# A change to a kernel

A Trainium2 kernel in Tile. Each change is traced through the code before it is run; then its result is given, and at the end why.

## The inputs

From the reference program:

~~~python
D_MODEL = 1024
BATCH = 1
SEQ = 512
DEPTH = 2
CTX_LEN = 256
GRID_W = 64
Q_BLOCK = 128
ROPE_THETA = 10000.0
EPS = 1e-6
F_GROUPS = 4
F_GROUP_DIM = 128
F_WIDTH = F_GROUPS * F_GROUP_DIM
MLA_HEADS = 8
MLA_Q_RANK = 256
MLA_KV_RANK = 256
MLA_NOPE_DIM = 64
MLA_ROPE_DIM = 32
MLA_QK_DIM = MLA_NOPE_DIM + MLA_ROPE_DIM
MLA_V_DIM = 64
MLA_WIDTH = MLA_HEADS * MLA_V_DIM
GQA_HEADS = 8
GQA_KV_HEADS = 2
GQA_GROUP = GQA_HEADS // GQA_KV_HEADS
GQA_HEAD_DIM = 64
GQA_WIDTH = GQA_HEADS * GQA_HEAD_DIM
GQA_KV_WIDTH = GQA_KV_HEADS * GQA_HEAD_DIM
N_BRANCHES = 3
D_FF = 4 * D_MODEL
N_MOD = 6
KV_COLS = MLA_KV_RANK + MLA_ROPE_DIM + 2 * GQA_KV_WIDTH
KV_SPLITS = (MLA_KV_RANK, MLA_KV_RANK + MLA_ROPE_DIM, MLA_KV_RANK + MLA_ROPE_DIM + GQA_KV_WIDTH)
REST_SPLITS = (F_WIDTH, F_WIDTH + MLA_Q_RANK, F_WIDTH + MLA_Q_RANK + GQA_WIDTH)
IN_COLS = KV_COLS + F_WIDTH + MLA_Q_RANK + GQA_WIDTH + N_BRANCHES * D_MODEL
kernel_name = "hybrid_fourier_mla_gqa_dit_prefix"
def setup_inputs(seed: int = 0) -> dict:
    key = jax.random.key(seed)
    ks = iter(jax.random.split(key, 32))
    def nrm(shape, scale):
        return jax.random.normal(next(ks), shape, jnp.float32) * scale
    def gain(shape):
        return 1.0 + nrm(shape, 0.02)
    L, D = DEPTH, D_MODEL
    beta = (8.0 * DEPTH) ** -0.25
    return {
        "x": nrm((BATCH, SEQ, D), 1.0),
        "c": nrm((BATCH, D), 1.0),
        "ctx": nrm((BATCH, CTX_LEN, D), 1.0),
        "c_ctx": nrm((D,), 1.0),
        "w_ada": nrm((L, D, N_MOD * D), 0.5 * D ** -0.5),
        "b_ada": nrm((L, N_MOD * D), 0.01),
        "w_in": nrm((L, D, IN_COLS), D ** -0.5),
        "b_gate": nrm((L, N_BRANCHES * D), 0.01),
        "mla_q_g": gain((L, MLA_Q_RANK)),
        "mla_kv_g": gain((L, MLA_KV_RANK)),
        "w_uq": nrm((L, MLA_Q_RANK, MLA_HEADS * MLA_QK_DIM), MLA_Q_RANK ** -0.5),
        "w_uk": nrm((L, MLA_KV_RANK, MLA_HEADS * MLA_NOPE_DIM), MLA_KV_RANK ** -0.5),
        "w_uv": nrm((L, MLA_KV_RANK, MLA_HEADS * MLA_V_DIM), MLA_KV_RANK ** -0.5),
        "gqa_q_g": gain((L, GQA_HEAD_DIM)),
        "gqa_k_g": gain((L, GQA_HEAD_DIM)),
        "w_fo": nrm((L, F_WIDTH, D), F_WIDTH ** -0.5),
        "w_mo": nrm((L, MLA_WIDTH, D), MLA_WIDTH ** -0.5),
        "w_go": nrm((L, GQA_WIDTH, D), GQA_WIDTH ** -0.5),
        "w_o": nrm((L, D, D), beta * D ** -0.5),
        "ln1_g": gain((L, D)),
        "ln1_b": nrm((L, D), 0.02),
        "w1": nrm((L, D, D_FF), D ** -0.5),
        "w2": nrm((L, D_FF, D), beta * D_FF ** -0.5),
        "ln2_g": gain((L, D)),
        "ln2_b": nrm((L, D), 0.02),
    }
def setup_inputs(seed=0):
    import zlib
    import numpy as np
    out = dict(_drawn_inputs(seed))
    spreads = {}
    factors = {'ctx': 8.0,
     'c_ctx': 5.103,
     'b_ada': 6.855,
     'b_gate': 8.0,
     'mla_q_g': 8.0,
     'mla_kv_g': 8.0,
     'w_uq': 8.0,
     'w_uk': 8.0,
     'w_uv': 2.696,
     'gqa_q_g': 8.0,
     'gqa_k_g': 8.0,
     'w_go': 2.734}
    for name, (base, spread) in spreads.items():
        noise = np.random.default_rng([zlib.crc32(name.encode()), seed]).standard_normal(out[name].shape)
        drawn = base * np.exp(spread * noise) if base else spread * noise
        out[name] = __import__('jax').numpy.asarray(drawn.astype(out[name].dtype))
    for name, factor in factors.items():
        out[name] = (out[name] * factor).astype(out[name].dtype)
    return out
~~~

## The kernel

This version passes the check below. Parts that the changes do not touch are left out, as marked.

~~~python
import itertools
import math
from contextlib import ExitStack
import numpy as np
import concourse.bass as bass
import concourse.tile as tile
from concourse import mybir
F32 = mybir.dt.float32
F32R = mybir.dt.float32r
AF = mybir.ActivationFunctionType
ALU = mybir.AluOpType
AXX = mybir.AxisListType.X
# ... lines 13 to 15 left out
D = 1024
SEQ = 512
# ... lines 18 to 25 left out
OFF_F, OFF_CQ, OFF_QG, OFF_GATE = 544, 1056, 1312, 1824
NGRP = 8
def shape_tables():
# ... lines 29 to 34 left out
    rows = np.repeat(np.arange(SEQ // 64), 64).astype(np.float32)
# ... lines 36 to 74 left out
class Act:
    def __init__(self, *parts):
        self.parts = [p if isinstance(p, list) else [(0, p.shape[1], p)] for p in parts]
    def at(self, part, k, sl=slice(None)):
        for k0, k1, t in self.parts[part]:
            if k0 <= k < k1:
                return t[:, k - k0, sl]
    def cols(self, part, sl):
        return [(k0, k1, t[:, :, sl]) for k0, k1, t in self.parts[part]]
class Build:
    def __init__(self, tc, A):
        self.tc, self.nc, self.A = tc, tc.nc, A
        self.es = ExitStack()
# ... lines 88 to 90 left out
    def pool(self, es, name, bufs=1, space=None, side=None):
        kw = {}
        if space is not None:
            kw["space"] = space
        if side is not None:
            kw["side"] = side
        if space is not DRAM:
            kw["reuse_waits"] = "tile"
        return es.enter_context(self.tc.tile_pool(name=name, bufs=bufs, **kw))
    def t(self, pool, shape, tag, dt=F32, bufs=None):
        self.n += 1
        kw = {} if bufs is None else {"bufs": bufs}
        return pool.tile(list(shape), dt, tag=tag, name=f"{tag}_{self.n}", **kw)
    def raw(self, pieces, shape):
        r = self.t(self.wp, shape, "raw", bufs=3)
        for sl, v in pieces:
            self.nc.sync.dma_start(r[sl], v)
        return r
    def split(self, src, shape):
        nc = self.nc
        hi = self.t(self.wp, shape, "wh", F32R, bufs=self.NW)
        lo = self.t(self.wp, shape, "wl", F32R, bufs=self.NW)
        nc.scalar.copy(hi, src)
        nc.vector.tensor_sub(lo, src, hi.bitcast(F32))
        return hi, lo
    def split_to(self, hi, lo, src):
        self.nc.scalar.copy(hi, src)
        self.nc.vector.tensor_sub(lo, src, hi.bitcast(F32))
    def chain(self, out, terms):
        n = len(terms)
        for i, (l, r) in enumerate(terms):
            self.nc.tensor.matmul(out, l, r, start=(i == 0), stop=(i == n - 1))
    def bank(self):
        return self.t(self.ps, [128, 512], "one", bufs=4)
    def two(self):
        return self.t(self.ps, [128, 2, 512], "two", bufs=2)
    def w(self, name, l):
        return self.A[name][l].rearrange("(k p) n -> p k n", p=128)
    def unitsA(self, view, c0, nchunk, K=8):
        for g in range(0, nchunk, 2):
            us = [tuple(self.t(self.wp, [128, K, 128], x, F32R, bufs=self.NW) for x in ("wh", "wl")) for _ in range(2)]
            for q in range(2):
                ks = slice(q * K // 2, (q + 1) * K // 2)
                r = self.raw([(slice(None), view[:, ks, c0 + g * 128:c0 + (g + 2) * 128])], [128, K // 2, 256])
                for u in range(2):
# ... lines 136 to 141 stand in the diff
        out = []
        for g in range(0, nk, kper):
            n = min(kper, nk - g)
            pieces = []
            c = 0
            for a, b in colpieces:
                pieces.append(((slice(None), slice(None), slice(c, c + b - a)), view[:, k0 + g:k0 + g + n, a:b]))
                c += b - a
            r = self.raw(pieces, [128, n, ncol])
            hi, lo = self.split(r, [128, n, ncol])
            out += [(hi[:, k], lo[:, k]) for k in range(n)]
        return out
    def termsA(self, unit, act, sl=slice(None), K=8):
        hi, lo = unit
        ts = []
        for k in range(K):
            ts += [(hi[:, k, :], act.at(0, k, sl)), (hi[:, k, :], act.at(1, k, sl)), (lo[:, k, :], act.at(0, k, sl))]
        return ts
    def termsB(self, lh, units, cols=slice(None)):
        ts = []
        for k, (hi, lo) in enumerate(units):
            a, b = lh(k)
            ts += [(a, hi[:, cols]), (a, lo[:, cols]), (b, hi[:, cols])]
        return ts
    def rstd(self, ms, n):
# ... lines 167 to 179 stand in the diff
        return mv[:, 0:1], rs
    def neg_mean(self, mu, rs):
        nb = self.t(self.sm, [128, 1], "nb", bufs=2)
        self.nc.vector.scalar_tensor_tensor(nb, mu, -1.0, rs, op0=ALU.mult, op1=ALU.mult)
        return nb
    def modulate(self, x, pool, cols, act, sl, quick):
        nc = self.nc
        mu, rs = self.ln_stats(x)
        nb = self.neg_mean(mu, rs)
        yield
        xn = self.t(pool, [128, D], "xn", bufs=2)
        nc.scalar.activation(xn, x, AF.Identity, bias=nb, scale=rs)
        yield
        ps = self.two()
# ... lines 194 to 196 left out
        for j in range(8):
            src = ps[:, j // 4, (j % 4) * 128:(j % 4 + 1) * 128]
            if quick and j % 2:
                nc.vector.tensor_scalar(h[:, j], src, cols[:, 0, j:j + 1], cols[:, 1, j:j + 1], op0=ALU.mult, op1=ALU.add)
            else:
                nc.scalar.activation(h[:, j], src, AF.Identity, bias=cols[:, 1, j:j + 1], scale=cols[:, 0, j:j + 1])
        yield
        for (k0, k1, hi), (_, _, lo) in zip(act.cols(0, sl), act.cols(1, sl)):
            if quick and k1 - k0 == 8:
                for a in (0, 4):
                    nc.scalar.copy(hi[:, a:a + 4], h[:, a:a + 4])
                    nc.vector.tensor_sub(lo[:, a:a + 4], h[:, a:a + 4], hi[:, a:a + 4].bitcast(F32))
# ... lines 209 to 217 stand in the diff
                i += 1
# ... lines 219 to 224 stand in the diff
        nc.sync.dma_start(cc[:, 0, :], A["c"][0].rearrange("(k p) -> p k", p=128))
        nc.scalar.dma_start(cc[:, 1, :], A["c_ctx"].rearrange("(k p) -> p k", p=128))
        th = self.t(self.sm, [128, 2, 8], "th", bufs=1)
        nc.scalar.activation(th, cc, AF.Tanh, scale=0.5)
        s = self.t(self.sm, [128, 2, 8], "silu", bufs=1)
        nc.vector.scalar_tensor_tensor(s, th, 1.0, cc, op0=ALU.add, op1=ALU.mult)
        nc.vector.tensor_scalar_mul(s, s, 0.5)
        self.s = s
    def mod_start(self, pool):
        nc, A = self.nc, self.A
        view = self.w("w_ada", 0)
        ws = {}
        for g in range(4):
            for q in (0, 3, 1, 2):
                w = ws[q, g] = self.t(pool, [128, 2, 512], "ada", bufs=8)
                nc.sync.dma_start(w, view[:, 2 * g:2 * g + 2, q * 512:(q + 1) * 512])
        acc = [self.t(pool, [128, 512], f"macc{s}", bufs=1) for s in range(2)]
        bc = self.t(pool, [128, 16], "bc")
        nc.scalar.dma_start(bc, A["b_ada"][0, 0:2048].rearrange("(k p) -> p k", p=128))
        ps = [self.bank() for _ in range(3)]
        for g in range(4):
            for q in (0, 3, 1, 2):
                w = ws[q, g]
                for e in range(2):
# ... lines 249 to 252 left out
                    for s in range(2):
                        sc = self.s[:, s, k:k + 1]
                        if k == 0:
                            nc.vector.tensor_scalar_mul(acc[s], w[:, e, :], sc)
                        else:
                            nc.vector.scalar_tensor_tensor(acc[s], w[:, e, :], sc, acc[s], op0=ALU.mult, op1=ALU.add)
        pc = self.bank()
# ... lines 260 to 265 left out
        for s in range(2):
            for j in range(4):
                nc.tensor.matmul(cols[:, s, 12 + j:13 + j], acc[s][:, j * 128:(j + 1) * 128], self.onef, start=True, stop=True)
        for s in range(2):
            dst = self.mc[0][0][s]
            nc.vector.tensor_add(dst[:, 1, :], cols[:, s, 0:8], bc[:, 0:8])
            nc.vector.scalar_tensor_tensor(dst[:, 0, :], cols[:, s, 8:16], 1.0, bc[:, 8:16], op0=ALU.add, op1=ALU.add)
    def mod_chunk(self, l, q, streams, pool):
# ... lines 274 to 281 stand in the diff
                for s in range(streams):
                    sc = self.s[:, s, 2 * g + k:2 * g + k + 1]
                    if g == 0 and k == 0:
                        nc.vector.tensor_scalar_mul(acc[s], r[:, k, :], sc)
                    else:
# ... lines 287 to 297 stand in the diff
    def mod_chunks(self, l, qs, pool):
        for q, streams in qs:
            yield from self.mod_chunk(l, q, streams, pool)
    def load_cols(self, l, sub, s):
        nc = self.nc
        o = 3 * sub * D
        dst = self.mc[l][sub][s]
        m = self.mods[l][s]
        nc.sync.dma_start(dst[:, 1, :], m[o:o + D].rearrange("(k p) -> p k", p=128))
        nc.sync.dma_start(dst[:, 0, :], m[o + D:o + 2 * D].rearrange("(k p) -> p k", p=128))
        nc.vector.tensor_scalar_add(dst[:, 0, :], dst[:, 0, :], 1.0)
    def cfg(self, l):
        self.l = l
        if l == 0:
            self.T, self.NB, self.NH, self.NT = TALL, 384, 2, 6
        else:
            self.T, self.NB, self.NH, self.NT = SEQ, 512, 1, 4
        self.TPH = self.NB // 128
    def block(self, shape, dt=F32R, small=False):
        return self.t(self.hbB if small else self.hbA, shape, "hbB" if small else "hbA", dt)
    def where(self, i):
        h, o = divmod(i, self.TPH)
        return h, slice(o * 128, (o + 1) * 128)
    def halves(self):
        return [(h, slice(h * self.NB, (h + 1) * self.NB)) for h in range(self.NH)]
    def tile_list(self):
        return list(range(self.NT)) + ([4, 5] if self.l else [])
    def xrow(self, l, i):
# ... lines 326 to 332 stand in the diff
            fp = self.pool(es, f"f{l}", side="right")
            cd = self.t(fp, [128, 2, 256], "cd", F32R)
            cs = self.t(fp, [128, 2, 2, 4, 258], "cs", F32R)
            if l == 0:
                cc = self.t(fp, [128, 2, 2, 2, 256], "cc", F32R)
            def tables():
                r = self.raw([(slice(None), A["dft_d"])], [128, 256])
                self.split_to(cd[:, 0], cd[:, 1], r)
                for x in range(2):
                    for v in range(2):
                        r = self.raw([(slice(None), A["dft_s"][:, x, 2 * v:2 * v + 2])], [128, 2, 258])
                        self.split_to(cs[:, 0, x, 2 * v:2 * v + 2], cs[:, 1, x, 2 * v:2 * v + 2], r)
                if l == 0:
                    r = self.raw([(slice(None), A["dft_c"])], [128, 2, 2, 256])
                    self.split_to(cc[:, 0], cc[:, 1], r)
            def group(g):
# ... lines 349 to 356 stand in the diff
                yield
                ab = self.block([128, 2, NT, 256], small=True)
                for i in range(0, NT, 2):
                    ps = self.bank().rearrange("p (a b) -> p a b", a=2)
                    for e in range(2):
                        s = slice((i + e) * 128, (i + e + 1) * 128)
                        self.chain(ps[:, e, :], [(u[:, 0, s], cd[:, 0]), (u[:, 0, s], cd[:, 1]), (u[:, 1, s], cd[:, 0])])
                    self.split_to(ab[:, 0, i:i + 2, :], ab[:, 1, i:i + 2, :], ps)
                yield
                pa, pb = self.bank(), self.bank()
                for v, p in ((1, pb), (0, pa)):
# ... lines 368 to 371 left out
                    self.chain(p[:, :258], ts)
# ... lines 373 to 377 left out
                if l == 0:
                    p = self.bank()
# ... lines 380 to 384 left out
                    self.chain(p[:, :256], ts)
                    nc.scalar.copy(f[:, 512:768], p[:, :256])
                nc.sync.dma_start(self.oT[l][0][g], f)
            self.skew(4, group, newest=True)
    def small_proj(self, l, hT, es_mla, es_gqa):
        nc, A = self.nc, self.A
        T, NT = self.T, self.NT
        mp = self.pool(es_mla, f"mla{l}", side="right")
        gp = self.pool(es_gqa, f"gqa{l}", side="right")
# ... lines 394 to 398 left out
        QG = [self.block([128, 8, 384] if l == 0 else [128, 4, 512], small=True) for _ in range(2)]
        self.qgv = (lambda h, i: QG[i // 3][:, h, (i % 3) * 128:(i % 3 + 1) * 128]) if l == 0 else (lambda h, i: QG[h // 4][:, h % 4, i * 128:(i + 1) * 128])
        view = self.w("w_in", l)
        with ExitStack() as es:
            tp = self.pool(es, f"sp{l}")
            def rope_tables(nm, scale):
                rt = self.raw([(slice(None), A["rope_g"])], [128, 2, 6, 64])
                tab = self.t(tp, [128, 2, 6, 64], "tab")
                gr = self.t(tp, [128, 64], "gr", bufs=1)
                nc.sync.dma_start(gr, A[nm][l].partition_broadcast(128))
                if scale != 1.0:
                    nc.vector.tensor_scalar_mul(gr, gr, scale)
                gb = lambda a, b: gr[:, a:b].unsqueeze(1).to_broadcast([128, 6, b - a])
                nc.vector.tensor_tensor(tab[:, 0], rt[:, 0], gb(0, 64), op=ALU.mult)
                nc.vector.tensor_tensor(tab[:, 1, :, 0:32], rt[:, 1, :, 0:32], gb(32, 64), op=ALU.mult)
                nc.vector.tensor_tensor(tab[:, 1, :, 32:64], rt[:, 1, :, 32:64], gb(0, 32), op=ALU.mult)
# ... lines 415 to 509 left out
            def queries(g):
                def f(units, tab, i):
                    ps = proj(units, i, 256)
                    psv = ps[:, :256].rearrange("p (h d) -> p h d", h=4)
                    sq = self.t(tp, [128, 4, 64], "qb", bufs=1)
# ... lines 515 to 542 left out
            ):
                if tabs:
                    tab = rope_tables(*tabs)
                units = self.unitsB(view, 0, 8, cols)
                for i in tiles:
                    nxt = f(units, tab if f is not ckv else None, i)
# ... lines 549 to 554 left out
    def gates(self, l, hT, tp):
        nc, A = self.nc, self.A
# ... lines 557 to 569 left out
        for j, unit, h, sl in order():
# ... lines 571 to 577 left out
        for _ in mods:
# ... lines 579 to 586 left out
        for _ in a:
            pass
    def score_steps(self, hd):
        nc = self.nc
        qf, kf, rs, col = hd["qf"], hd["kf"], hd["rs"], hd["col"]
# ... lines 592 to 610 left out
    def value_steps(self, hd):
        nc = self.nc
        vf, dst = hd["vf"], hd["dst"]
        st = {}
# ... lines 615 to 617 left out
                nc.tensor.transpose(pt[:, i * 128:(i + 1) * 128], hd["ex"][:, i, tt * 128:(tt + 1) * 128], self.ident)
# ... lines 619 to 650 left out
        T = [lambda t=t: tr(t) for t in range(6)]
# ... lines 652 to 656 left out
    def branch_out(self, l, pool, b):
        nc = self.nc
        NB = self.NB
        view = self.w("w_go" if b else "w_fo", l)
        def rows(sl):
# ... lines 662 to 673 left out
        nxt = weights(0)
        store = lambda: None
        for h, sl in self.halves():
            o = rows(sl)
            for j in range(8):
# ... lines 679 to 685 left out
                for k in range(4):
                    for n, (p, q) in enumerate(((0, 0), (0, 1), (1, 0))):
                        nc.tensor.matmul(ps[:, :NB], w[:, p, k], o[:, k, q], start=(k == 0 and n == 0), stop=(k == 3 and n == 2))
                    if k == 1 and (j < 7 or h < self.NH - 1):
                        nxt = weights((j + 1) % 8)
# ... lines 691 to 706 left out
    def run_heads(self, heads, fill, then=None):
# ... lines 708 to 711 left out
        for n in range(len(heads) + 1):
# ... lines 713 to 715 left out
            T, V = self.value_steps(prev) if prev else ([], [])
            T, V, S = T[::-1], V[::-1], S[::-1]
            pop = lambda q: q.pop()() if q else None
# ... lines 719 to 736 left out
    def normalise(self, l, branch, grp, rs, pairs):
        nc = self.nc
        NT, T = self.NT, self.T
# ... lines 740 to 761 left out
    def gqa_heads(self, l):
        NT = self.NT
# ... lines 764 to 776 left out
    def head(self, l, branch, grp, g, qf, kf, vf, prep):
        if g == 0:
            self.grp_state = {"rs": self.t(self.sm, [128, self.NT, 4], "rsum", bufs=2), "pairs": [None, None]}
        st = self.grp_state
# ... lines 781 to 787 left out
    def mla_weights(self, l):
        nc, A = self.nc, self.A
# ... lines 790 to 794 left out
        def weights(p):
            raw = self.t(self.wp, [128, 2, 3, 128], "raw", bufs=3)
# ... lines 797 to 804 left out
    def mla(self, l, ap, fill):
        nc, A = self.nc, self.A
        T, NT, NB = self.T, self.NT, self.NB
        with ExitStack() as es:
            xp = self.pool(es, f"mx{l}", side="right")
            tq = self.t(xp, [128, 2, T], "tq")
            nc.sync.dma_start(tq, A["tq"][:, :, :T])
            kb = [self.t(xp, [128, 2, TALL], f"kb{e}", F32R) for e in range(2)]
            for e in range(2):
                r = slice(64, 128) if e == 0 else slice(0, 64)
                nc.vector.tensor_copy(kb[e][r], self.kr4[r].bitcast(F32))
            V = [self.block([128, 6, 4, 2, 64], small=(l == 1 and g == 1)) for g in range(2)]
            uv, ws, weights = self.uvw
            uv = [(uv[0][:, k], uv[1][:, k]) for k in range(2)]
            for tt in range(6):
                s = slice(tt * 128, (tt + 1) * 128)
                ps = self.bank()
                self.chain(ps, self.termsB(lambda k: (self.ckvT[:, k, 0, s], self.ckvT[:, k, 1, s]), uv))
                for g in range(2):
                    src = ps[:, g * 256:(g + 1) * 256].rearrange("p (h d) -> p h d", h=4)
                    self.split_to(V[g][:, tt, :, 0, :], V[g][:, tt, :, 1, :], src)
            heads = []
            qbs = {}
            def prep(h):
                e = h % 2
                wh, wl = ws[h // 2]
                if e == 0:
                    qbs[h // 2] = self.block([128, 2, 2, T], small=True)
                    for th in range(2):
                        s = slice(th * 384, (th + 1) * 384)
                        ps = self.bank()
# ... lines 836 to 838 left out
                        self.chain(ps[:, :384], ts)
                        for f in range(2):
                            r = slice(f * 64, (f + 1) * 64)
                            self.split_to(kb[f][r, 0, s], kb[f][r, 1, s], ps[r, :384])
                qb = qbs[h // 2]
                for hf, s in self.halves():
                    ps = self.bank()
# ... lines 846 to 848 left out
                    self.chain(ps[:, :NB], ts)
                    qs = self.t(ap, [128, NB], "ot", bufs=2)
                    nc.vector.tensor_tensor(qs, ps[:, :NB], tq[:, e, s], op=ALU.mult)
                    self.split_to(qb[:, e, 0, s], qb[:, e, 1, s], qs)
                if e == 1 and h < 7:
                    weights(h // 2 + 1)
            for h in range(8):
                e = h % 2
                def qf(i, h=h, e=e):
                    s = slice(i * 128, (i + 1) * 128)
                    qb = qbs[h // 2]
                    return [qb[:, e, 0, s], qb[:, e, 0, s], qb[:, e, 1, s]]
                def kf(sl, e=e):
                    return [kb[e][:, 0, sl], kb[e][:, 1, sl], kb[e][:, 0, sl]]
                def vf(tt, h=h):
                    return V[h // 4][:, tt, h % 4].rearrange("p a b -> p (a b)")
                heads.append(self.head(l, 1, h // 4, h % 4, qf, kf, vf, lambda h=h: prep(h)))
            self.run_heads(heads, fill)
# ... lines 867 to 873 stand in the diff
            for jp in range(0, 8, 2):
                hi, lo = gen.next()
                for e in range(2):
                    c = slice(e * 128, (e + 1) * 128)
                    g = self.t(tp, [128, T], "g", bufs=6)
                    nc.sync.dma_start(g, self.gT[l][8 + jp + e])
                    y = self.t(tp, [128, T], "y", bufs=6)
                    nc.sync.dma_start(y, self.yG[l][jp + e])
                    for h, sl in self.halves():
                        ps = self.bank()
                        ts = []
                        for k in range(4):
                            oh, ol = (self.om[k // 2][:, k % 2, part, sl] for part in range(2))
                            ts += [(hi[:, k, c], oh), (hi[:, k, c], ol), (lo[:, k, c], oh)]
                        self.chain(ps[:, :NB], ts)
                        nc.vector.scalar_tensor_tensor(g[:, sl], g[:, sl], 1.0, ps[:, :NB], op0=ALU.add, op1=ALU.mult)
                        nc.vector.tensor_add(y[:, sl], y[:, sl], g[:, sl])
                        mh, ml = M[h].at(0, jp + e), M[h].at(1, jp + e)
                        nc.scalar.activation(mh, y[:, sl], AF.Copy, scale=0.5)
                        nc.vector.scalar_tensor_tensor(ml, y[:, sl], 0.5, mh.bitcast(F32), op0=ALU.mult, op1=ALU.subtract)
        return M
    def unitsM(self, name, l):
        b = self
        view = self.w(name, l)
        class G:
            j = 0
            def next(s):
                c = slice(s.j * 256, (s.j + 1) * 256)
                s.j += 1
                r = b.raw([(slice(None), view[:, :, c])], [128, 4, 256])
                return b.split(r, [128, 4, 256])
        return G()
    def affine_rows(self, pool, name, l):
# ... lines 907 to 915 stand in the diff
        yield
    def alloc_hT2(self):
        if self.l == 0:
            return Act(self.block([128, 8, self.NB]), self.block([128, 8, self.NB]))
        hi = [(k, k + 4, self.block([128, 4, self.NB], small=True)) for k in (0, 4)]
        lo = self.block([128, 8, self.NB])
        return Act(hi, [(0, 4, lo[:, 0:4]), (4, 8, lo[:, 4:8])])
    def out_proj(self, l, M, rp, lp):
        nc, A = self.nc, self.A
        NT = self.NT
# ... lines 926 to 932 stand in the diff
            gm = []
            for s in range(2 if l == 0 else 1):
                g = self.t(lp, [128, 512], f"gm{s}")
                nc.sync.dma_start(g, self.mods[l][s][2 * D + ch * 512:2 * D + (ch + 1) * 512].partition_broadcast(128))
                gm.append(g)
            def part(i):
                h, ts = self.where(i)
                xh = self.t(lp, [128, 512], "xh", bufs=2)
                nc.sync.dma_start(xh, self.xrow(l, i)[:, c])
                ps = self.bank()
                self.chain(ps, self.termsB(lambda k: (M[h].at(0, k, ts), M[h].at(1, k, ts)), units))
                r = rows[i]
                nc.vector.tensor_tensor(r[:, c], ps, gm[0 if i < 4 else 1], op=ALU.mult)
                nc.vector.scalar_tensor_tensor(r[:, c], xh, ALPHA, r[:, c], op0=ALU.mult, op1=ALU.add)
            def last(i):
# ... lines 948 to 954 stand in the diff
                    hT.append(self.alloc_hT2())
                yield from self.modulate(r, lp, self.mc[l][1][0 if i < 4 else 1], hT[h], ts, i == NT - 1)
# ... lines 957 to 966 stand in the diff
        v1, v2 = self.w("w1", l), self.w("w2", l)
        acc = [self.t(rp, [128, D], "r") for _ in range(NT)]
        es = ExitStack()
        up = self.pool(es, f"u{l}")
        mods = self.mod_chunks(1, [(q, 2 if q < 4 else 1) for q in range(12)], up) if l == 0 else iter(())
        gms = []
        def w2_terms(U, units, i, half):
            h, o = divmod(i, self.TPH)
            s = slice(o * 128, (o + 1) * 128)
            return self.termsB(lambda k: (U[h][:, k, 0, s], U[h][:, k, 1, s]), units[half])
        for g in range(NGRP):
            if g % 2 == 0:
# ... lines 979 to 1001 stand in the diff
                for ch in range(2):
                    c = slice(ch * 512, (ch + 1) * 512)
                    units = {ch: self.unitsB(v2, g * gcf, gcf, [(ch * 512, (ch + 1) * 512)])}
                    for i in range(NT):
                        ps = self.bank()
                        self.chain(ps, w2_terms(U, units, i, ch))
                        if i % 3 == 2:
                            next(mods, None)
                        if g == 0:
                            nc.scalar.copy(acc[i][:, c], ps)
                        else:
                            nc.vector.tensor_add(acc[i][:, c], acc[i][:, c], ps)
            if g == NGRP - 3:
                for _ in mods:
                    pass
            if g == NGRP - 2:
                for i in range(NT):
                    if i in (0, 4):
# ... lines 1020 to 1032 stand in the diff
        g2, b2 = self.affine_rows(lp, "ln2_g", l), self.affine_rows(lp, "ln2_b", l)
        units = {ch: self.unitsB(v2, (NGRP - 1) * gcf, gcf, [(ch * 512, (ch + 1) * 512)]) for ch in range(2)}
        def tile(i):
            r = acc[i]
            for ch in range(2):
                c = slice(ch * 512, (ch + 1) * 512)
                ps = self.bank()
                self.chain(ps, w2_terms(U, units, i, ch))
                t = self.t(lp, [128, 512], "yg", bufs=2)
# ... lines 1042 to 1050 stand in the diff
        self.NW = 5
        self.KEEP = 8
        self.LATE = 3
        cp = self.pool(es, "const")
        self.sm = self.pool(es, "small")
        self.wp = self.pool(es, "w")
        self.ps = self.pool(es, "ps", space=PSUM)
        dp = self.pool(es, "dram", space=DRAM)
        self.ident = self.t(cp, [128, 128], "ident")
        nc.scalar.dma_start(self.ident, A["ident"])
# ... lines 1061 to 1073 left out
        self.mods = [[dt([6 * D], f"md{l}{s}") for s in range(2)] for l in range(2)]
        T = [TALL, SEQ]
# ... lines 1076 to 1079 left out
        self.x1 = [[dt([128, D], f"x1{l}{i}") for i in range(T[l] // 128)] for l in range(2)]
        self.xs = [dt([128, D], f"xs{i}") for i in range(4)]
        hb_es = ExitStack()
# ... lines 1083 to 1085 left out
        hT = [Act(self.block([128, 8, 384]), self.block([128, 8, 384])) for _ in range(2)]
        with ExitStack() as e2:
            lp = self.pool(e2, "p1", side="right")
            sf = self.t(lp, [4, 2, 128], "self")
            nc.scalar.dma_start(sf, A["sel"])
            nc.vector.tensor_copy(self.sel, sf)
            self.mod_start(lp)
            xT = [self.block([128, 8, 384], F32, small=True) for _ in range(2)]
            for i in range(6):
                x = self.t(lp, [128, D], "x", bufs=3)
                nc.scalar.dma_start(x, self.xrow(0, i))
                mu, rs = self.ln_stats(x)
                nb = self.neg_mean(mu, rs)
                nc.scalar.activation(x, x, AF.Identity, bias=nb, scale=rs)
# ... lines 1100 to 1103 left out
                nc.scalar.copy(xT[h][:, :, o * 128:(o + 1) * 128], ps.rearrange("p a (b c) -> p (a b) c", b=4))
            fgen = self.unitsA(self.w("w_in", 0), OFF_F, 4)
            first = [next(fgen), next(fgen)]
            for j in range(8):
                for h, segs in ((0, ((0, 384, 0),)), (1, ((0, 128, 0), (128, 384, 1)))):
                    for a, b, s in segs:
                        m = self.mc[0][0][s]
                        nc.gpsimd.tensor_scalar(xT[h][:, j, a:b], xT[h][:, j, a:b], m[:, 0, j:j + 1], m[:, 1, j:j + 1], op0=ALU.mult, op1=ALU.add)
# ... lines 1112 to 1118 stand in the diff
                nt = len(self.tile_list())
                gates = self.gates(l, hT, gtp)
                self.interleave(self.small_proj(l, hT, em, eg), 3 * nt + 2 * self.NT, gates, 24 * self.NH - self.LATE)
                heads = self.gqa_heads(l)
                first_scores = heads[0]["scores"] = self.score_steps(heads[0])
                for _ in range(4):
                    first_scores.pop(0)()
                    next(gates, None)
                for _ in gates:
                    pass
            with ExitStack() as ea:
                ap = self.ap = self.pool(ea, f"at{l}")
                steps, calls = 32 * self.NH, 9 * (7 if l == 0 else 6)
                fill = self.branch_out(l, ap, 0)
                self.run_heads(heads, self.paced(fill, steps, calls), lambda: self.mla_weights(l))
                eg.close()
                fill = itertools.chain(fill, self.branch_out(l, ap, 2))
                self.mla(l, ap, self.paced(fill, steps - self.KEEP, calls))
                for _ in fill:
                    pass
            em.close()
            M = self.merge(l)
            if l == 0:
                for s in range(2):
# ... lines 1143 to 1155 stand in the diff
                for s in range(2):
                    self.load_cols(1, 0, s)
                nxt = {}
                def after(i, r):
                    if i < 4:
                        nc.sync.dma_start(self.xs[i], r)
                    if not nxt:
                        hb_es.close()
                        self.hbA = self.pool(hb_es, "hbA1", bufs=3)
                        nxt["h"] = [Act(self.block([128, 8, 512]), self.block([128, 8, 512]))]
                        c = self.block([128, 2, 8, 256])
                        self.hTc = Act(c[:, 0], c[:, 1])
                    act, j = (nxt["h"][0], i) if i < 4 else (self.hTc, i - 4)
                    yield from self.modulate(r, lp, self.mc[1][0][0 if i < 4 else 1], act, slice(j * 128, (j + 1) * 128), i == 5)
            else:
# ... lines 1171 to 1181 stand in the diff
        "gqa_q_g", "gqa_k_g", "w_fo", "w_mo", "w_go", "w_o", "ln1_g", "ln1_b", "w1", "w2", "ln2_g", "ln2_b"]
def program(nc, arrays):
    A = {n: nc.dram_tensor(f"in_{n}_dram", a.shape, mybir.dt.from_np(a.dtype), kind="ExternalInput").ap() for n, a in arrays.items()}
    A["out"] = nc.dram_tensor("out_0_dram", (1, SEQ, D), F32, kind="ExternalOutput").ap()
    with tile.TileContext(nc) as tc:
        Build(tc, A).run()
def kernel(**inputs):
    import concourse.bacc as bacc
    from concourse.bass_utils import run_bass_kernel_spmd
# ... lines 1191 to 1196 left out
~~~

## The check

Each version is built for the chip and then run in the instruction-level simulator with its race detector on. The run must end, and the outputs must be finite and agree with the reference within bounds. A version can fail by a data race, a semaphore race, a deadlock, NaN or inf, wrong values, a read of memory that it has not written, or a refusal by the build. The simulator fills memory that was never written with NaN and refuses most reads of bytes that still belong to an earlier tile. Tile gives a tile its slot at its first write; tiles of one tag take their slots in the order in which the code first writes them, while other ready work may be reordered; a deadlock over slots is found when the kernel is built.

## Change 1, to the kernel above

~~~diff
--- before.py
+++ after.py
@@ -136,6 +136,14 @@
                     self.split_to(us[u][0][:, ks], us[u][1][:, ks], r[:, :, u * 128:(u + 1) * 128])
             yield us[0]
             yield us[1]
+    def ahead(self, view, c0, n):
+        out = []
+        for u in range(n):
+            r = self.raw([(slice(None), view[:, :, c0 + u * 128:c0 + (u + 1) * 128])], [128, 8, 128])
+            hi, lo = (self.t(self.wx, [128, 8, 128], x, F32R, bufs=self.NX) for x in ("xh", "xl"))
+            self.split_to(hi, lo, r)
+            out.append((hi, lo))
+        return out
     def unitsB(self, view, k0, nk, colpieces):
         ncol = sum(b - a for a, b in colpieces)
         kper = min(1024 // ncol, nk)
@@ -167,13 +175,17 @@
         nc = self.nc
         nc.gpsimd.tensor_scalar_add(ms, ms, EPS)
         nc.gpsimd.tensor_tensor(ms, ms, self.mhalf[:, :n], op=ALU.pow)
-    def ln_stats(self, x):
+    def half_stats(self, x, st, i):
+        self.nc.vector.bn_stats(st[:, i], x[:, i * 512:(i + 1) * 512])
+    def ln_stats(self, x, st=None):
         nc = self.nc
-        st = self.t(self.sm, [128, 2, 6], "st", bufs=2)
+        known = st is not None
+        if not known:
+            st = self.t(self.sm, [128, 2, 6], "st", bufs=2)
         mv = self.t(self.sm, [128, 2], "mv", bufs=3)
         rs = self.t(self.sm, [128, 1], "rs", bufs=3)
-        for i in range(2):
-            nc.vector.bn_stats(st[:, i], x[:, i * 512:(i + 1) * 512])
+        for i in range(known, 2):
+            self.half_stats(x, st, i)
         nc.vector.bn_aggr(mv, st)
         nc.vector.tensor_scalar_add(rs, mv[:, 1:2], EPS)
         nc.gpsimd.tensor_tensor(rs, rs, self.mhalf[:, 0:1], op=ALU.pow)
@@ -209,9 +221,9 @@
             else:
                 nc.scalar.copy(hi, h[:, k0:k1])
                 (nc.vector if quick else nc.gpsimd).tensor_tensor(lo, h[:, k0:k1], hi.bitcast(F32), op=ALU.subtract)
-    def skew(self, n, start, newest=False):
+    def skew(self, n, start, newest=False, fill=iter(()), at=0):
         live = []
-        i = 0
+        i = r = 0
         while i < n or live:
             if i < n:
                 live.append(start(i))
@@ -219,6 +231,9 @@
             for g in live[::-1] if newest else list(live):
                 if next(g, self) is self:
                     live.remove(g)
+            if r >= at:
+                next(fill, None)
+            r += 1
     def silu(self):
         nc, A = self.nc, self.A
         cc = self.t(self.sm, [128, 2, 8], "cc", bufs=1)
@@ -274,8 +289,6 @@
         nc, A = self.nc, self.A
         view = self.w("w_ada", l)
         acc = [self.t(pool, [128, 512], f"macc{s}", bufs=1) for s in range(streams)]
-        b = self.t(pool, [1, 512], "mb", bufs=1)
-        nc.sync.dma_start(b, A["b_ada"][l, q * 512:(q + 1) * 512].unsqueeze(0))
         for g in range(4):
             r = self.raw([(slice(None), view[:, 2 * g:2 * g + 2, q * 512:(q + 1) * 512])], [128, 2, 512])
             for k in range(2):
@@ -287,11 +300,12 @@
                         nc.vector.scalar_tensor_tensor(acc[s], r[:, k, :], sc, acc[s], op0=ALU.mult, op1=ALU.add)
             yield
         hl = [self.split(acc[s], [128, 512]) for s in range(streams)]
+        b = self.raw([(slice(None), A["b_ada"][l, q * 512:(q + 1) * 512].unsqueeze(0))], [1, 512])
         yield
         for s in range(streams):
             ps = self.bank()
             self.chain(ps[:1, :], [(self.one[:, 0:1], x) for x in hl[s]])
-            r = self.t(pool, [1, 512], "mrow", bufs=1)
+            r = acc[s][0:1, :]
             nc.vector.tensor_add(r, ps[:1, :], b)
             nc.sync.dma_start(self.mods[l][s][q * 512:(q + 1) * 512].unsqueeze(0), r)
         yield
@@ -326,7 +340,7 @@
         if l == 0:
             return self.A["x"][0, i * 128:(i + 1) * 128, :] if i < 4 else self.A["ctx"][0, (i - 4) * 128:(i - 3) * 128, :]
         return self.xs[i]
-    def fourier(self, l, hT, units):
+    def fourier(self, l, hT, units, pre):
         nc, A = self.nc, self.A
         T, NT = self.T, self.NT
         with ExitStack() as es:
@@ -349,8 +363,11 @@
                 unit = next(units)
                 u = self.t(fp, [128, 2, T], "u", F32R, bufs=2)
                 for h, sl in self.halves():
-                    ps = self.bank()
-                    self.chain(ps[:, :self.NB], self.termsA(unit, hT[h]))
+                    if g < len(pre):
+                        ps = pre[g]
+                    else:
+                        ps = self.bank()
+                        self.chain(ps[:, :self.NB], self.termsA(unit, hT[h]))
                     self.split_to(u[:, 0, sl], u[:, 1, sl], ps[:, :self.NB])
                 if g == 0:
                     tables()
@@ -867,7 +884,7 @@
     def merge(self, l):
         nc, A = self.nc, self.A
         T, NB = self.T, self.NB
-        M = [Act(*[self.block([128, 8, NB], small=(l == 0 and h == 0)) for _ in range(2)]) for h in range(self.NH)]
+        M = [Act(*[self.block([128, 8, NB], small=(l == 0 and h == 1)) for _ in range(2)]) for h in range(self.NH)]
         with ExitStack() as es:
             tp = self.pool(es, f"mt{l}", side="right")
             gen = self.unitsM("w_mo", l)
@@ -907,9 +924,9 @@
         r = self.t(pool, [128, D], name)
         self.nc.sync.dma_start(r, self.A[name][l].partition_broadcast(128))
         return r
-    def ln_affine(self, x, g, b):
+    def ln_affine(self, x, g, b, st):
         nc = self.nc
-        mu, rs = self.ln_stats(x)
+        mu, rs = self.ln_stats(x, st)
         nc.vector.scalar_tensor_tensor(x, x, mu, g, op0=ALU.subtract, op1=ALU.mult)
         yield
         nc.vector.scalar_tensor_tensor(x, x, rs, b, op0=ALU.mult, op1=ALU.add)
@@ -926,7 +943,17 @@
         g1, b1 = self.affine_rows(lp, "ln1_g", l), self.affine_rows(lp, "ln1_b", l)
         view = self.w("w_o", l)
         rows = [self.t(rp, [128, D], "r") for _ in range(NT)]
+        sts = [self.t(self.sm, [128, 2, 6], "str", bufs=6) for _ in range(NT)]
         hT = []
+        v1 = self.w("w1", l)
+        n = self.NB if self.NH == 2 else 256
+        pre = []
+        def start():
+            for unit in self.early:
+                ps = self.bank()
+                self.chain(ps[:, :n], self.termsA(unit, hT[0], slice(0, n)))
+                pre.append(ps)
+                yield
         for ch in range(2):
             c = slice(ch * 512, (ch + 1) * 512)
             units = self.unitsB(view, 0, 8, [(ch * 512, (ch + 1) * 512)])
@@ -948,7 +975,7 @@
                 part(i)
                 yield
                 r = rows[i]
-                yield from self.ln_affine(r, g1, b1)
+                yield from self.ln_affine(r, g1, b1, sts[i])
                 nc.sync.dma_start(self.x1[l][i], r)
                 h, ts = self.where(i)
                 if ts.start == 0:
@@ -957,10 +984,15 @@
             if ch == 0:
                 for i in range(NT):
                     part(i)
+                    self.half_stats(rows[i], sts[i], 0)
+                self.early = self.ahead(v1, 0, self.NX)
             else:
-                self.skew(NT, last)
-        return hT
-    def mlp(self, l, hT, rp, lq):
+                fill = start()
+                self.skew(NT, last, fill=fill, at=8 if l == 0 else 7)
+        for _ in fill:
+            pass
+        return hT, pre
+    def mlp(self, l, hT, pre, rp, lq):
         nc, A = self.nc, self.A
         NT, NB, T = self.NT, self.NB, self.T
         gcf = DFF // NGRP // 128
@@ -979,23 +1011,25 @@
                 U = [self.t(up, [128, gcf, 2, NB], "u", F32R, bufs=self.NH) for _ in range(self.NH)]
             else:
                 U = [self.block([128, gcf, 2, NB], small=(l == 0)) for _ in range(self.NH)]
-            def w1(j, unit, h, n0, n):
-                ps = self.bank()
-                self.chain(ps[:, :n], self.termsA(unit, hT[h], slice(n0, n0 + n)))
+            def w1(j, unit, h, n0, n, ps=None):
+                if ps is None:
+                    ps = self.bank()
+                    self.chain(ps[:, :n], self.termsA(unit, hT[h], slice(n0, n0 + n)))
                 a = self.t(up, [128, NB], "relu", bufs=2)
                 nc.scalar.activation(a[:, :n], ps[:, :n], AF.Relu)
-                q = self.t(up, [128, NB], "sq", bufs=2)
-                nc.vector.scalar_tensor_tensor(q[:, :n], ps[:, :n], 0.0, a[:, :n], op0=ALU.max, op1=ALU.mult)
-                self.split_to(U[h][:, j, 0, n0:n0 + n], U[h][:, j, 1, n0:n0 + n], q[:, :n])
+                nc.vector.scalar_tensor_tensor(a[:, :n], ps[:, :n], 0.0, a[:, :n], op0=ALU.max, op1=ALU.mult)
+                self.split_to(U[h][:, j, 0, n0:n0 + n], U[h][:, j, 1, n0:n0 + n], a[:, :n])
                 next(mods, None)
-            gen = self.unitsA(v1, g * gcf * 128, gcf)
             if g == 0:
-                us = list(gen)
+                us = self.early
                 for h, n0, n in [(h, 0, NB) for h in range(2)] if self.NH == 2 else [(0, 0, 256), (0, 256, 256)]:
                     for j, unit in enumerate(us):
-                        w1(j, unit, h, n0, n)
+                        w1(j, unit, h, n0, n, pre.pop(0) if pre else None)
+                for j, unit in enumerate(self.unitsA(v1, len(us) * 128, gcf - len(us)), len(us)):
+                    for h in range(self.NH):
+                        w1(j, unit, h, 0, NB)
             else:
-                for j, unit in enumerate(gen):
+                for j, unit in enumerate(self.unitsA(v1, g * gcf * 128, gcf)):
                     for h in range(self.NH):
                         w1(j, unit, h, 0, NB)
             if g < NGRP - 1:
@@ -1020,13 +1054,12 @@
                         gm = self.t(lq, [128, D], "gm", bufs=1 if l else 2)
                         nc.sync.dma_start(gm, self.mods[l][0 if i < 4 else 1][5 * D:6 * D].partition_broadcast(128))
                         gms.append(gm)
-                    x1 = self.t(lq, [128, D], "x1", bufs=1)
-                    nc.sync.dma_start(x1, self.x1[l][i])
+                    x1 = self.raw([(slice(None), self.x1[l][i])], [128, D])
                     nc.gpsimd.tensor_tensor(acc[i], acc[i], gms[-1], op=ALU.mult)
                     nc.vector.scalar_tensor_tensor(acc[i], x1, ALPHA, acc[i], op0=ALU.mult, op1=ALU.add)
         es.close()
         return acc, U, w2_terms, gcf, gms
-    def mlp_end(self, l, acc, U, w2_terms, gcf, gms, lp, after):
+    def mlp_end(self, l, acc, U, w2_terms, gcf, gms, lp, after, fill):
         nc, A = self.nc, self.A
         NT = self.NT
         v2 = self.w("w2", l)
@@ -1042,9 +1075,11 @@
                 nc.vector.tensor_tensor(t, ps, gms[0 if i < 4 else 1][:, c], op=ALU.mult)
                 nc.gpsimd.tensor_tensor(r[:, c], r[:, c], t, op=ALU.add)
             yield
-            yield from self.ln_affine(r, g2, b2)
+            yield from self.ln_affine(r, g2, b2, None)
             yield from after(i, r)
-        self.skew(NT, tile)
+        self.skew(NT, tile, fill=fill, at=7)
+        for _ in fill:
+            pass
     def run(self):
         tc, nc, A = self.tc, self.nc, self.A
         es = self.es
@@ -1112,7 +1147,11 @@
                     self.split_to(hT[h].at(0, j), hT[h].at(1, j), xT[h][:, j, :])
         for l in range(DEPTH):
             self.cfg(l)
-            self.fourier(l, hT, itertools.chain(first, fgen) if l == 0 else self.unitsA(self.w("w_in", l), OFF_F, 4))
+            if l == 0:
+                self.fourier(l, hT, itertools.chain(first, fgen), [])
+            else:
+                self.fourier(l, hT, itertools.chain(self.early, self.unitsA(self.w("w_in", l), OFF_F + 256, 2)), pre)
+                exf.close()
             em, eg = ExitStack(), ExitStack()
             with ExitStack() as e2:
                 gtp = self.pool(e2, f"gt{l}")
@@ -1143,13 +1182,16 @@
                     self.load_cols(0, 1, s)
             else:
                 self.load_cols(1, 1, 0)
+            self.NX = 2 if l == 0 else 4
+            ex = ExitStack()
+            self.wx = self.pool(ex, f"wx{l}", side="right")
             er = ExitStack()
             rp = self.pool(er, f"rows{l}", bufs=self.NT, side="right")
             with ExitStack() as e2:
                 lp = self.pool(e2, f"op{l}", side="right")
-                hT = self.out_proj(l, M, rp, lp)
+                hT, pre = self.out_proj(l, M, rp, lp)
             lq = self.pool(er, f"lq{l}", side="right")
-            acc, U, w2t, gcf, gms = self.mlp(l, hT, rp, lq)
+            acc, U, w2t, gcf, gms = self.mlp(l, hT, pre, rp, lq)
             e2 = ExitStack()
             lp = self.pool(e2, f"le{l}", side="right")
             if l == 0:
@@ -1171,11 +1213,25 @@
                 def after(i, r):
                     nc.sync.dma_start(A["out"][0, i * 128:(i + 1) * 128, :], r)
                     yield
-            self.mlp_end(l, acc, U, w2t, gcf, gms, lp, after)
+            pre = []
+            def begin():
+                ps = [self.bank() for _ in self.early]
+                for s in (slice(0, 256), slice(256, 512)):
+                    for unit, p in zip(self.early, ps):
+                        self.chain(p[:, s], self.termsA(unit, nxt["h"][0], s))
+                        yield
+                pre.extend(ps)
+            if l == 0:
+                self.early = self.ahead(self.w("w_in", 1), OFF_F, 2)
+            self.mlp_end(l, acc, U, w2t, gcf, gms, lp, after, begin() if l == 0 else iter(()))
             if l == 0:
                 hT = nxt["h"]
             e2.close()
             er.close()
+            if l == 0:
+                exf = ex
+            else:
+                ex.close()
         hb_es.close()
         es.close()
 _INS = ["x", "c", "ctx", "c_ctx", "w_ada", "b_ada", "w_in", "b_gate", "mla_q_g", "mla_kv_g", "w_uq", "w_uk", "w_uv",
~~~

### Trace

1. The hunks in order.
- `ahead`: one `raw` tile per unit, then `xh`/`xl` tiles (4 KiB per partition) in pool `wx`, bufs `NX`.
- `half_stats`/`ln_stats`: statistics may be half filled beforehand.
- `skew`: steps a `fill` generator once per round, from round `at`.
- `mod_chunk`: bias goes to `raw`; result row goes into `acc[s][0:1, :]`; tags `mb`, `mrow` go.
- `fourier`: groups 0 and 1 may take a finished PSUM bank from `pre`.
- `merge`: at layer 0 the tags of M[0] and M[1] swap.
- `ln_affine`: takes `st`.
- `out_proj`: `str` tiles, early w1 units, generator `start`.
- `mlp`: consumes `pre`, `relu` squared in place, `x1` through `raw`.
- `mlp_end`: takes `fill`.
- `run`: `wx` pools, `begin`, `exf`.

2. Statistics. `range(known, 2)` runs i = 0, 1 for False and i = 1 for True. `self.half_stats(rows[i], sts[i], 0)` follows `part(i)` at ch 0, which wrote columns 0:512. At ch 1 `part(i)` writes only 512:1024, then `ln_stats` fills `st[:, 1]` before `bn_aggr(mv, st)`. Both halves have a writer, under the same tile. Six `str` slots cover NT = 6; layer 1 takes four after their readers are finished.

3. Does `start` read hT before it is written? A tile started in round i runs: matmul (i), statistics and first affine op (i+1), second affine op (i+2, ended by the printed `yield`), x1 store, allocation and `modulate` statistics (i+3), xn (i+4), transposes and h (i+5), split into hi/lo (i+6). Lines 194 to 196 are left out; they must hold the transposes and the allocation of `h`, and an extra yield there cannot be seen. At layer 0 n = 384 needs tiles 0, 1, 2; tile 2 is split in round 8, and `fill` is stepped after the live loop with `at=8`. At layer 1 n = 256 needs tiles 0 and 1, done in round 7, and `at=7`. The fill is last in its round, so the reads are traced after the writes.

4. Does `begin` do the same? `after` adds no yield before `modulate`, so tile i is again split in round i+6. Round 7: unit 0, columns 0:256, tiles 0 and 1 (rounds 6 and 7). Round 8: unit 1. Round 9: unit 0, columns 256:512, tiles 2 (round 8) and 3 (round 9). Round 10: unit 1. Round 11: tile 5 is split and `pre.extend(ps)` runs. `nxt["h"]` exists from round 3. The closure's `pre` is the fresh list that layer 1 passes to `fourier`.

5. Two groups with `start=True` in one bank: the second chain clears the bits of the whole bank. The Trainium skill's PSUM page states that the clear takes bits, not data, and that the danger is a still-open group. The 0:256 chain is closed (24 matmuls) before the 256:512 chain on that bank starts, and no later matmul accumulates into 0:256. Both halves survive.

6. Bank slots: tag `one` has 4. Layer 0 `start` holds 2 through `mlp` g = 0; `w1` for h = 0 pops both in order j = 0, 1 with n = 384, equal to what was computed. `mods` can use the other two. Layer 1 holds all 4: is a bank wanted before one is freed? The last `part(3)` is in round 3, `modulate` uses `two`, and `mods` is empty. `w1` for (0, 0, 256) pops j = 0..3; only then does (0, 256, 256) ask for a bank. So the fifth tile's write waits only on earlier readers. `begin` holds 2; all tile matmuls of `mlp_end` are traced by round 5, and in layer 1 group 0 reads `pre[0]`, group 1 `pre[1]`, with two more slots for `ab`. No cycle appears.

7. Unit indices. gcf = 4. Layer 0: early j = 0, 1, then `unitsA(v1, 256, 2)` enumerated from 2. Layer 1: four early, then zero chunks, an empty loop. `fourier` at layer 1: `next(units)` uses up the two early units for g = 0, 1, then `OFF_F + 256` supplies g = 2, 3. Columns agree.

8. `wx` life. At layer 0 the second `ahead` reuses both `xh`/`xl` slots; their last readers are w1 at g = 0, h = 1, all earlier. `wx0` stays at the bottom of the right side, `f1` opens above it and closes, then `exf.close()`. Layer 1 opens wx1, rows, op and closes in reverse. Nesting holds.

9. `mod_chunk`. `hl` reads `acc[s]` before the add overwrites row 0; the store then reads that row, and the next chunk's `macc` tile (bufs 1) waits for it. `tensor_add(r, ps[:1, :], b)` has one PSUM input, starts at partition 0, and has shapes [1, 512]. Can `b` block `raw`? It is held across one yield. Between two `next(mods)` in `mlp` at most two raws follow (a `unitsA` pair or one `unitsB` of nk = 4, kper = 2), each consumed at once; three slots suffice there. The drain at `NGRP - 3` precedes the six x1 raws of `NGRP - 2`.

10. `wh`/`wl`, 5 slots: at g = 0 layer 0 now two units plus two `hl`, no more than what four listed units needed. The call count of `next(mods)` from `w1` in g = 0 stays 8 (4 + 4).

11. `w1` in place: `a` is in1 and out with the same access pattern, in0 in PSUM, fp32. The Trainium skill's Vector page warns of same-engine and overlapping writes; here the overlap is exact and two-source ops have no 2-port mode, so each element is read before it is written. The next reader `split_to` gets Tile's waits. `max(ps,0)*relu(ps)` is the same value.

12. `merge` swap: M takes two `hbA` and two `hbB` blocks at layer 0 as earlier, all [128, 8, 384]. M[0] is now in `hbA`, last read in round 2, while hT2[1] is first written in round 9, so its slots come free sooner. U blocks in `hbB` follow M[1]'s last read in round 5.

13. Space: 16 KiB at layer 0 and 32 KiB at layer 1 are added, and `sq`, `x1`, `mb`, `mrow` are removed. The `hbA`/`hbB` counts (lines 1083 to 1085) and constants are left out, so no total can be formed. `raw` tiles stay at 4 KiB.

14. Weighing: no fault was found. The riskiest new access is the early read of hT in `begin`, closed by `self.skew(NT, tile, fill=fill, at=7)` with the fill stepped after the live tiles. What remains open is SBUF space and an unseen yield. The forecast is a pass.

Verdict before the run: it passes the check (chance of passing: 84 in 100).

### Result

The version passed the check.

## Why change 1 passed

A near version read memory that it had not written, or went out of bounds:

~~~text
RuntimeError: Attempt to read data for sbuf tensor hbA_1595_8557 (id: 1075) accessed memory that's potentially conflicting with
  - hbA_1302_7009 (line 103, 
~~~

From that version to this one:

~~~diff
--- before.py
+++ after.py
@@ -222,7 +222,7 @@
                 nc.scalar.copy(hi, h[:, k0:k1])
                 (nc.vector if quick else nc.gpsimd).tensor_tensor(lo, h[:, k0:k1], hi.bitcast(F32), op=ALU.subtract)
-    def skew(self, n, start, newest=False, fill=iter(())):
+    def skew(self, n, start, newest=False, fill=iter(()), at=0):
         live = []
-        i = 0
+        i = r = 0
         while i < n or live:
             if i < n:
@@ -232,6 +232,7 @@
                 if next(g, self) is self:
                     live.remove(g)
-            if i == n:
+            if r >= at:
                 next(fill, None)
+            r += 1
     def silu(self):
         nc, A = self.nc, self.A
@@ -987,5 +988,8 @@
                 self.early = self.ahead(v1, 0, self.NX)
             else:
-                self.skew(NT, last, fill=start())
+                fill = start()
+                self.skew(NT, last, fill=fill, at=8 if l == 0 else 7)
+        for _ in fill:
+            pass
         return hT, pre
     def mlp(self, l, hT, pre, rp, lq):
@@ -1074,5 +1078,7 @@
             yield from self.ln_affine(r, g2, b2, None)
             yield from after(i, r)
-        self.skew(NT, tile, fill=fill)
+        self.skew(NT, tile, fill=fill, at=7)
+        for _ in fill:
+            pass
     def run(self):
         tc, nc, A = self.tc, self.nc, self.A
~~~

The riskiest point is a matmul traced before the splits that write its operand. A tile started in round i reaches its hi/lo split in round i+6, on the printed yields.

In `out_proj` at layer 0, `start` reads columns 0:384 of `hT[0]`, so it needs tiles 0 to 2, and tile 2 is split in round 8. At layer 1 it reads 0:256, complete in round 7. The line `at=8 if l == 0 else 7` matches both. In `mlp_end`, `at=7` lets `begin` read 0:256 in rounds 7 and 8, then 256:512 in rounds 9 and 10; tile 3 is split in round 9. `next(fill, None)` stands after the loop over live tiles, so the split is traced first within a round.

The near version stepped the fill `if i == n`. That is already true in round 5 with six tiles and in round 3 with four, while tile 0 is split only in round 6. All three uses were too early. Its message, a read of `hbA_1595_8557` meeting `hbA_1302_7009`, fits an activation block read before it was written, over an older block's bytes. The use is not named; likely it is the layer 0 `out_proj`, the first one traced. The rule comes from the check's text: most reads of bytes that still belong to an earlier tile are refused.

On a chip. No chip run of this version is shown, and a pass in the simulator leaves that open.

The trace in hindsight. The forecast was right. Steps 3 and 4 decided it: they recount to tile 2 in round 8, tiles 0 and 1 by round 7, and tile 3 in round 9, against `at=8` and `at=7`. The near version breaks exactly there.



Step 3 rested on left-out lines 194 to 196: "an extra yield there cannot be seen". One extra yield would put tile 2's split in round 9, after the fill of round 8, so the pass supports the count. Step 13 could form no space total; the build's success settles that the allocation fits. Step 6's finding that no slot cycle appears is borne out by the build and the run.

To carry over. When matmuls are slipped into a skewed loop as filler, count the round in which the last tile they read is written, and check both the filler's first round and its place within that round for every use and tile count.
